# A change to a kernel

A Trainium2 kernel in raw Bass. Each change is traced through the code before it is run; then its result is given, and at the end why.

## The inputs

From the reference program:

~~~python
D_MODEL = 1024
BATCH = 1
SEQ = 2048
DEPTH = 1
DEC_BATCH = 8
DEC_SEQ = 1
PAST_LEN = 16384
PAGE_SIZE = 128
HEAD_DIM = 128
RET_HEADS = 4
RET_W = RET_HEADS * HEAD_DIM
MLA_HEADS = 4
MLA_NOPE = 128
MLA_ROPE = 64
MLA_V = 128
MLA_W = MLA_HEADS * MLA_V
Q_LORA = 384
KV_LORA = 256
MEM_HEADS = 4
MEM_W = MEM_HEADS * HEAD_DIM
N_MEM = 256
D_MIX = RET_W + MLA_W + MEM_W
RET_CHUNK = 128
Q_BLOCK = 128
ROPE_BASE = 10000.0
EPS = 1e-6
MLA_SCALE = (MLA_NOPE + MLA_ROPE) ** -0.5
MEM_SCALE = HEAD_DIM ** -0.5
IN_SIZES = (RET_W, RET_W, RET_W, Q_LORA, KV_LORA, MLA_ROPE, MEM_W, D_MIX)
D_IN = RET_W * 3 + Q_LORA + KV_LORA + MLA_ROPE + MEM_W + D_MIX
kernel_name = 'hybrid_retention_mla_memory_step'
_drawn_inputs = setup_inputs
def setup_inputs(seed: int = 0) -> dict:
    key = jax.random.key(seed)
    ks = jax.random.split(key, 24)
    f32 = jnp.float32
    N_PAGES = PAST_LEN // PAGE_SIZE
    n_used = DEC_BATCH * N_PAGES
    N_PHYS = n_used + n_used // 4
    nrm = lambda k, shape, scale: jax.random.normal(k, shape, f32) * scale
    gain = lambda k, shape: 1.0 + 0.02 * jax.random.normal(k, shape, f32)
    perm = jax.random.permutation(ks[6], N_PHYS)
    page_table = perm[:n_used].reshape(DEC_BATCH, N_PAGES).astype(jnp.int32)
    return {
        'x_prompt': nrm(ks[0], (BATCH, SEQ, D_MODEL), 1.0),
        'x_sample': nrm(ks[1], (DEC_BATCH, DEC_SEQ, D_MODEL), 1.0),
        'mem_prompt': nrm(ks[2], (BATCH, N_MEM, D_MODEL), 1.0),
        'cache_ckv': nrm(ks[3], (DEPTH, N_PHYS, PAGE_SIZE, KV_LORA), 1.0),
        'cache_kpe': nrm(ks[4], (DEPTH, N_PHYS, PAGE_SIZE, MLA_ROPE), 1.0),
        'page_table': page_table,
        'state_ret': nrm(ks[5], (DEPTH, DEC_BATCH, RET_HEADS, HEAD_DIM, HEAD_DIM), 0.1),
        'cache_mem_k': nrm(ks[7], (DEPTH, DEC_BATCH, N_MEM, MEM_HEADS, HEAD_DIM), 1.0),
        'cache_mem_v': nrm(ks[8], (DEPTH, DEC_BATCH, N_MEM, MEM_HEADS, HEAD_DIM), 1.0),
        'norm_g': gain(ks[9], (DEPTH, D_MODEL)),
        'w_in': nrm(ks[10], (DEPTH, D_MODEL, D_IN), D_MODEL ** -0.5),
        'ret_gn_g': gain(ks[11], (DEPTH, RET_W)),
        'mla_qnorm_g': gain(ks[12], (DEPTH, Q_LORA)),
        'w_uq': nrm(ks[13], (DEPTH, Q_LORA, MLA_HEADS, MLA_NOPE + MLA_ROPE), Q_LORA ** -0.5),
        'w_uk': nrm(ks[14], (DEPTH, KV_LORA, MLA_HEADS, MLA_NOPE), KV_LORA ** -0.5),
        'mla_kvnorm_g': gain(ks[15], (DEPTH, KV_LORA)),
        'w_uv': nrm(ks[16], (DEPTH, KV_LORA, MLA_HEADS, MLA_V), KV_LORA ** -0.5),
        'mem_norm_g': gain(ks[17], (DEPTH, D_MODEL)),
        'w_mem_kv': nrm(ks[18], (DEPTH, D_MODEL, 2 * MEM_W), D_MODEL ** -0.5),
        'w_out': nrm(ks[19], (DEPTH, D_MIX, D_MODEL), D_MIX ** -0.5),
        'final_norm_g': gain(ks[20], (D_MODEL,)),
    }
def setup_inputs(seed=0):
    import zlib
    import numpy as np
    out = dict(_drawn_inputs(seed))
    spreads = {}
    factors = {'cache_ckv': 8.0,
     'cache_kpe': 8.0,
     'ret_gn_g': 71.991,
     'mla_qnorm_g': 8.0,
     'mla_kvnorm_g': 8.994,
     'mem_norm_g': 23.714,
     'final_norm_g': 25.174,
     'cache_mem_k': 7.934,
     'cache_mem_v': 6.682}
    for name, (base, spread) in spreads.items():
        noise = np.random.default_rng([zlib.crc32(name.encode()), seed]).standard_normal(out[name].shape)
        drawn = base * np.exp(spread * noise) if base else spread * noise
        out[name] = __import__('jax').numpy.asarray(drawn.astype(out[name].dtype))
    for name, factor in factors.items():
        out[name] = (out[name] * factor).astype(out[name].dtype)
    return out
~~~

## The kernel

This version passes the check below. Parts that the changes do not touch are left out, as marked.

~~~python
from contextlib import ExitStack
import numpy as np
import concourse.bass as bass
from concourse import mybir
F32 = mybir.dt.float32
F32R = mybir.dt.float32r
I32 = mybir.dt.int32
ALU = mybir.AluOpType
ACT = mybir.ActivationFunctionType
AX_X = mybir.AxisListType.X
RMAX = bass.bass_isa.ReduceOp.max
P = 128
# ... lines 13 to 15 left out
PAST = 16384
PAGE = 128
# ... lines 18 to 31 left out
MLA_SCALE = float((HD + ROPE) ** -0.5)
MEM_SCALE = float(HD ** -0.5)
# ... lines 34 to 40 left out
class Room:
# ... lines 42 to 44 left out
    def sb(self, name, shape, dt=F32):
        return self.ctx.enter_context(self.nc.sbuf_tensor(f"{self.tag}_{name}", shape, dt))
    def ps(self, name, shape, dt=F32):
        return self.ctx.enter_context(self.nc.psum_tensor(f"{self.tag}_{name}", shape, dt))
    def sem(self, name):
        self.sems.append(self.nc.alloc_semaphore(f"{self.tag}_{name}"))
        return self.sems[-1]
# ... lines 52 to 54 left out
def linker(eng, sem):
    c = Count()
    def link(ins):
        ins.then_inc(sem, 1)
        eng.wait_ge(sem, c.up())
    link.count = c
    return link
def inverse_root(dve, link, v, r, a):
    link(dve.tensor_scalar(a.bitcast(I32), v.bitcast(I32), 1, None, ALU.logical_shift_right))
    link(dve.tensor_scalar(r.bitcast(I32), a.bitcast(I32), -1.0, float(0x5F3759DF), ALU.mult, ALU.add))
    for _ in range(3):
        link(dve.scalar_tensor_tensor(a, r, -0.5, r, ALU.mult, ALU.mult))
        link(dve.tensor_tensor(a, a, v, ALU.mult))
        link(dve.scalar_tensor_tensor(r, a, 1.5, r, ALU.add, ALU.mult))
def rms_scale(dve, link, x, square, stat, n):
    link(dve.tensor_tensor_reduce(out=square, in0=x, in1=x, scale=1.0, scalar=0.0, op0=ALU.mult, op1=ALU.add,
                                  accum_out=stat[:, 0:1]))
    link(dve.tensor_scalar(stat[:, 1:2], stat[:, 0:1], 1.0 / n, EPS, ALU.mult, ALU.add))
    inverse_root(dve, link, stat[:, 1:2], stat[:, 2:3], stat[:, 3:4])
def memory_keys_values(nc, t):
    with ExitStack() as ctx:
# ... lines 76 to 90 left out
        with nc.Block() as block:
            @block.sync
            def _(sp):
# ... lines 94 to 107 left out
            def _(dve):
                link = linker(dve, chain)
# ... lines 110 to 118 left out
            def _(act):
# ... lines 120 to 126 left out
            def _(pe):
# ... lines 128 to 169 left out
def project(nc, t):
    with ExitStack() as ctx:
# ... lines 172 to 179 left out
        with ExitStack() as ctx2:
# ... lines 181 to 198 left out
            with nc.Block() as block:
                @block.sync
                def _(sp):
# ... lines 202 to 210 left out
                def _(pool):
# ... lines 212 to 216 left out
                def _(dve):
                    link = linker(dve, chain)
# ... lines 219 to 223 left out
                    for g in range(GROUPS_X):
                        j = g % 2
                        dve.wait_ge(sum_ok, QUAD * (g + 1))
                        link(dve.tensor_scalar(stat[:, j, 0, :], total[:, QUAD * g:QUAD * (g + 1)], 1.0 / D, EPS,
                                               ALU.mult, ALU.add))
                        inverse_root(dve, link, stat[:, j, 0, :], stat[:, j, 1, :], stat[:, j, 2, :])
# ... lines 230 to 245 left out
                def _(act):
# ... lines 247 to 263 left out
                def _(pe):
# ... lines 265 to 295 left out
        with nc.Block() as block:
            @block.gpsimd
            def _(pool):
# ... lines 299 to 303 left out
            def _(sp):
# ... lines 305 to 343 left out
            def _(act):
# ... lines 345 to 374 left out
            def _(dve):
# ... lines 376 to 381 left out
                def rotate(n):
# ... lines 383 to 401 left out
                    dve.tensor_tensor(turned[:, y % 2, :, :], by_cos[:, :, :], by_sin[:, :, :], ALU.add).then_inc(turned_ok, 1)
# ... lines 403 to 422 left out
            def _(pe):
                for s, (kind, c0, w) in enumerate(STRIPES):
                    j = s % 2
                    pe.wait_ge(w_lo, s + 1)
                    for n in range(first_tile[s], first_tile[s + 1]):
# ... lines 428 to 431 left out
                        for k in range(KD):
                            for x, wt in ((xh, wh), (xh, wl), (xl, wh)):
                                flags = dict(start=(k == 0 and x is xh and wt is wh), stop=(k == KD - 1 and x is xl))
# ... lines 435 to 443 left out
                    for k in range(KD):
                        for x, wt in ((sh, wh), (sh, wl), (sl, wh)):
                            mm = pe.matmul(ps_row[:, j, 0:w], x[:, k, :], wt[:, j, k, 0:w],
                                           start=(k == 0 and x is sh and wt is wh), stop=(k == KD - 1 and x is sl))
# ... lines 448 to 450 left out
        self.sem = sem
# ... lines 452 to 458 left out
NORM = ("squares", "root", "norm")
TASKS = ("cqT", "ckvT", "qpe", "qnT", "knT", "val", "qaT", "qbT")
def prompt_latent_attention(nc, t):
    with ExitStack() as ctx:
# ... lines 463 to 538 left out
        with nc.Block() as block:
            @block.sync
            def _(sp):
# ... lines 542 to 577 left out
            def _(dve):
                link = linker(dve, chain)
# ... lines 580 to 590 left out
                def squares(b):
# ... lines 592 to 594 left out
                    for n, (x, w) in enumerate(((cq, QL), (ckv, KVL))):
                        link(dve.tensor_tensor_reduce(out=square[:, 0:w], in0=x, in1=x, scale=1.0, scalar=0.0, op0=ALU.mult,
                                                      op1=ALU.add, accum_out=stat[:, n:n + 1]))
                        link(dve.tensor_scalar(stat[:, 2 + n:3 + n], stat[:, n:n + 1], 1.0 / w, EPS, ALU.mult, ALU.add))
                def norm(b):
# ... lines 600 to 610 left out
                    link(dve.tensor_tensor(kpe[:, j, :], k_cos[:, :], k_sin[:, :], ALU.add))
                    link(dve.tensor_copy(k_parts[:, 0, :], kpe[:, j, :]))
                    dve.tensor_tensor(k_parts[:, 1, :], kpe[:, j, :], k_parts[:, 0, :], ALU.subtract).then_inc(normed, 1)
                def scores(u):
# ... lines 615 to 618 left out
                    for n, (c, w) in enumerate(chunks(u)):
# ... lines 620 to 622 left out
                        dve.tensor_tensor_reduce(out=row[:, s, c * P:(c + w) * P], in0=ps_s[:, (first_chunk[u] + n) % 3, 0:w * P],
                                                 in1=m, scale=1.0, scalar=-3.0e38, op0=ALU.add, op1=ALU.max,
# ... lines 625 to 628 left out
                def normalise(u):
                    s = u % ROWS
                    n = (u // HEADS + 1) * P
                    dve.wait_ge(exp_ok, u + 1)
                    link(dve.reciprocal(soft[:, s, 3:4], soft[:, s, 2:3]))
                    dve.tensor_scalar(row[:, s, 0:n], row[:, s, 0:n], soft[:, s, 3:4], None, ALU.mult).then_inc(row_ok, 1)
                def values(u):
                    if u + 2 < units:
                        normalise(u + 2)
                def task(k, b):
                    j = b % 2
                    if k == "qpe":
# ... lines 641 to 645 left out
                        link(dve.tensor_tensor(q_rot[:, :, :], q_cos[:, :, :], q_sin[:, :, :], ALU.add))
# ... lines 647 to 658 left out
                for what, n in order():
                    if what == "squares":
                        squares(n)
                    elif what == "root":
                        inverse_root(dve, link, stat[:, 2:4], stat[:, 4:6], stat[:, 6:8])
# ... lines 664 to 669 left out
                    elif what == "turn":
                        if n == 0:
                            normalise(0)
                            normalise(1)
# ... lines 674 to 676 left out
            def _(act):
# ... lines 678 to 734 left out
            def _(pe):
# ... lines 736 to 831 left out
def merge(nc, t):
    with ExitStack() as ctx:
# ... lines 834 to 865 left out
        with nc.Block() as block:
            @block.sync
            def _(sp):
# ... lines 869 to 912 left out
            def _(dve):
                for m in (gated_ok, lo_ok, h_ok, y_ok):
                    m.start(dve)
                STEPS = 2 + 11
# ... lines 917 to 925 left out
                def rows(b, i, j, w):
                    n = Count(b * STEPS)
                    def link(ins):
                        ins.then_inc(chain, 1)
                        dve.wait_ge(chain, n.up())
# ... lines 931 to 933 left out
                    dve.tensor_tensor(h[0:w, :], ps[0:w, j, :], x[0:w, j, :], ALU.add).then_inc(h_ok.sem, 1)
                    dve.wait_ge(h_ok.sem, h_ok.of(b))
                    dve.wait_ge(y_out[j], (i + 1) * 16)
                    link(dve.tensor_tensor_reduce(out=y[0:w, j, :], in0=h[0:w, :], in1=h[0:w, :], scale=1.0, scalar=0.0,
                                                  op0=ALU.mult, op1=ALU.add, accum_out=stat[0:w, 0:1]))
                    link(dve.tensor_scalar(stat[0:w, 1:2], stat[0:w, 0:1], 1.0 / D, EPS, ALU.mult, ALU.add))
                    inverse_root(dve, link, stat[0:w, 1:2], stat[0:w, 2:3], stat[0:w, 3:4])
# ... lines 941 to 959 left out
            def _(act):
# ... lines 961 to 990 left out
            def _(pe):
# ... lines 992 to 997 left out
                def body(b, i, j, w, first=False):
# ... lines 999 to 1002 left out
                    for c in range(JC):
                        if first and c % 2 == 0:
                            pe.wait_ge(w_ok, c // 2 + 1)
                        for a, wt in ((hi, wh), (hi, wl), (lo, wh)):
                            for n in range(2):
                                mm = pe.matmul(ps[0:w, j, n * 512:(n + 1) * 512], a[:, c, :], wt[:, c, n * 512:(n + 1) * 512],
                                               start=(c == 0 and a is hi and wt is wh), stop=(c == JC - 1 and a is lo))
# ... lines 1010 to 1016 left out
GP = 16
TPP = PAGE * GP // P
STEPS = DEC * PAST // (PAGE * GP)
# ... lines 1020 to 1025 left out
PER_SET = STEPS // SETS
# ... lines 1027 to 1030 left out
STRIDE = STEPS // BLOCKS
PIECES = ((0, 4), (4, 8), (8, 10))
def sample_attention_and_retention(nc, t):
    with ExitStack() as ctx:
        r = Room(nc, ctx, "sa")
        pages = r.sb("pages", [STEPS, GP], I32)
        pages_f = r.sb("pages_f", [STEPS, GP])
        pagesT = r.sb("pagesT", [GP, STEPS])
        spread = r.sb("spread", [GP, P])
        sub = r.sb("sub", [P, 1])
        index = r.sb("index", [P, STEPS], I32)
# ... lines 1042 to 1071 left out
         p_ps, p_ok, pv_ps, acc_ok, fin_dve, fin_pe, fin_act, out) = [
            r.sem(n) for n in ("consts acc_clear acc_in q_clear q_ok chain pages_ok index_ps index_ok t_ok s_ps low_ok exp_ok "
                               "p_ps p_ok pv_ps acc_ok fin_dve fin_pe fin_act out").split()]
        nat_in = [r.sem(f"nat_in{k}") for k in range(DEEP)]
        ckv_rows = t["cache_ckv"].rearrange("a n (s t) c -> (a n s) (t c)", s=SUB)
        kpe_rows = t["cache_kpe"].rearrange("a n (s t) c -> (a n s) (t c)", s=SUB)
        CONSTS = 7 + SETS + 3 * QUADS
        m = Room(nc, ctx, "rm")
        z = m.sb("z", [P, 2, 3 * W3])
        mq = m.sb("mq", [P, 2, HEADS, P])
        mkT = m.sb("mkT", [P, HEADS, NMEM])
        mv = m.sb("mv", [P, 2, W3])
        mask = m.sb("mask", [P, HEADS, P])
        gain = m.sb("gain", [P, HEADS])
        qT = m.sb("qT", [P, HEADS, P])
        kT = m.sb("kT", [P, HEADS, P])
        scT = m.sb("scT", [P, HEADS, P])
        state = m.sb("state", [P, HEADS, HD])
        stats = m.sb("stats", [P, HEADS, 6])
        mean_var = m.sb("mean_var", [P, HEADS, 2])
        var = m.sb("var", [P, HEADS])
        root = m.sb("root", [P, HEADS])
        tmp = m.sb("tmp", [P, HEADS])
        shift = m.sb("shift", [P, HEADS])
        normed = m.sb("normed", [P, HEADS, HD])
        bias = m.sb("bias", [P, HEADS])
        m_total = m.sb("total", [P, HEADS])
        m_inv = m.sb("inv", [P, HEADS])
        m_probs = m.sb("probs", [P, HEADS, NMEM])
        probsT = m.sb("probsT", [P, HEADS, 2, P])
        cat_r = m.sb("cat_r", [P, HEADS, P])
        cat_m = m.sb("cat_m", [P, HEADS, P])
        bank_a = m.ps("bank_a", [P, HEADS, P])
        bank_b = m.ps("bank_b", [P, HEADS, P])
        bank_m = m.ps("bank_m", [P, HEADS, NMEM])
        bank_c = bank_m[:, 0:2, :].rearrange("p a (c q) -> p (a c) q", c=2)
        (m_consts, qT_ps, kT_ps, mem_ps, st_ps, sc_ps, out_ps, pT_ps, pv_ps_m, rT_ps, qT_ok, kT_ok,
         bias_ok, exp_ok_m, scT_ok, inv_ok, pn_ok, state_ok, root_ok, pT_ok, cat_m_ok, normed_ok, cat_r_ok, state_out) = [
# ... lines 1110 to 1115 stand in the diff
        M_CONSTS = 5
        def begun(g, after):
            b, rest = divmod(g - after, STRIDE)
            return b if rest == 0 and 0 <= b < BLOCKS else None
        with nc.Block() as block:
            @block.sync
            def _(sp):
                for u in range(SETS):
                    sp.dma_start(pages[u * PER_SET:(u + 1) * PER_SET, :].rearrange("s (i k) -> s i k", i=QUADS),
                                 t["page_table"][u * QUADS:(u + 1) * QUADS, :].rearrange("i (s k) -> s i k", k=PAGES_SEEN))\
                      .then_inc(consts, 16)
                for to, of in ((spread[:, :], t["c_spread"]), (sub[:, :], t["c_sub"]), (ident[:, :], t["c_ident"]),
                               (fold[:, :, :].rearrange("p u n -> p (u n)"), t["c_fold"]),
                               (pull[:, :, :].rearrange("p i n -> p (i n)"), t["c_pull"]),
                               (low[:, 0, :], t["s_low"]),
                               (w_uv[:, :, :], t["w_uv"].rearrange("a (c p) h d -> p (a c) (h d)", p=P))):
                    sp.dma_start(to, of).then_inc(consts, 16)
                for i in range(QUADS):
                    for s in range(3):
                        sp.dma_start(q_in[i * QR:(i + 1) * QR, s, :, :],
                                     t["s_q"][:, s * HEADS * DEC:(s + 1) * HEADS * DEC].rearrange("(k c) n -> c k n", c=QR))\
                          .then_inc(consts, 16)
                sp.wait_ge(acc_clear, 1)
                for i in range(QUADS):
                    new = t["s_acc"].rearrange("a (u i n) -> a i u n", i=QUADS, n=VW)[:, i, :, :]
                    sp.dma_start(acc[i * HEADS:(i + 1) * HEADS, :, :], new.to_broadcast([HEADS, SETS, VW])).then_inc(acc_in, 16)
                for to, of in ((mkT[:, :, :].rearrange("p h m -> p (h m)"), t["s_mkT"]),
                               (mv[:, :, :], t["s_mv"].rearrange("(b p) n -> p b n", p=P)),
                               (mask[:, :, :].rearrange("p h q -> p (h q)"), t["c_ret_mask"]),
                               (state[:, :, :].rearrange("p h d -> p (h d)"), t["c_zero"])):
                    sp.dma_start(to, of).then_inc(m_consts, 16)
                sp.dma_start(gain[:, :], t["ret_gn_g"].rearrange("a (h d) -> d (a h)", d=HD), allow_slow_non_contiguous=True)\
                  .then_inc(m_consts, 16)
                def load(b):
                    if b >= 2:
                        sp.wait_ge(out_ps, b - 1)
                        sp.wait_ge(st_ps, b - 1)
                        sp.wait_ge(mem_ps, b - 1)
                        sp.wait_ge(qT_ps, b - 1)
                        sp.wait_ge(kT_ps, b - 1)
                    j, rows = b % 2, slice(b * P, (b + 1) * P)
                    sp.dma_start(z[:, j, :], t["s_zn"][rows, 0:3 * W3]).then_inc(z_in[j], 16)
                    sp.dma_start(mq[:, j, :, :], t["s_zt"][0:W3, rows].rearrange("(h p) q -> p h q", p=P)).then_inc(z_in[j], 16)
                def store(b):
                    sp.wait_ge(cat_m_ok, b + 1)
                    sp.dma_start(t["s_cat"][b, :, 2 * W3:], cat_m[:, :, :].rearrange("p h q -> p (h q)")).then_inc(cat_m_out, 16)
                    sp.wait_ge(cat_r_ok, b + 1)
                    sp.dma_start(t["s_cat"][b, :, 0:W3], cat_r[:, :, :].rearrange("p h q -> p (h q)")).then_inc(cat_r_out, 16)
                load(0)
                load(1)
                for b in range(BLOCKS):
                    if b + 2 < BLOCKS:
                        load(b + 2)
                    store(b)
                sp.wait_ge(state_ok, BLOCKS)
                sp.dma_start(t["new_ret_p"].rearrange("a b h d e -> d (a b h) e"), state[:, :, :]).then_inc(state_out, 16)
                sp.wait_ge(state_out, 16)
                sp.wait_ge(cat_m_out, 16 * BLOCKS)
                sp.wait_ge(cat_r_out, 16 * BLOCKS)
                sp.wait_ge(fin_dve, 5)
                sp.dma_start(t["s_cats"][:, HEADS * DEC:2 * HEADS * DEC], cats[:, :, :].rearrange("p h b -> p (h b)")).then_inc(out, 16)
# ... lines 1177 to 1184 stand in the diff
                    pool.indirect_dma_start(out=nat[:, g % DEEP, :, :].rearrange("p t c -> p (t c)"), out_offset=None,
                                            in_=ckv_rows, in_offset=where).then_inc(nat_in[g % DEEP], 16)
                    pool.indirect_dma_start(out=kp[:, g % DEEP, :, :].rearrange("p t c -> p (t c)"), out_offset=None,
                                            in_=kpe_rows, in_offset=where).then_inc(nat_in[g % DEEP], 16)
            @block.vector
            def _(dve):
                link = linker(dve, chain)
                dve.memset(acc[:, :, :].rearrange("p b n -> p (b n)"), 0.0).then_inc(acc_clear, 1)
                dve.memset(q32[:, :, :, :].rearrange("p u c n -> p (u c n)"), 0.0).then_inc(q_clear, 1)
                dve.memset(ps_o[:, :], 0.0)
                dve.memset(none[:, :], 0.0)
                dve.wait_ge(consts, 16 * CONSTS)
                dve.tensor_copy(pages_f[:, :], pages[:, :]).then_inc(pages_ok, 1)
                dve.wait_ge(q_clear, 1)
                for u in range(SETS):
                    for i in range(QUADS):
                        b = u * QUADS + i
                        part = slice(i * QR, (i + 1) * QR)
                        last = dve.tensor_copy(q32[part, u, :, i * HEADS:(i + 1) * HEADS],
                                               q_in[part, :, :, :].rearrange("p s k (h b) -> p (s k) h b", b=DEC)[:, :, :, b])
                last.then_inc(q_ok, 1)
                dve.wait_ge(index_ps, 1)
                dve.tensor_copy(pagesT[:, :], ps_s[0:GP, 0, 0:STEPS]).then_inc(pages_ok, 1)
                dve.wait_ge(index_ps, 2)
                dve.tensor_scalar(index[:, :], ps_s[:, 1, 0:STEPS], float(SUB), sub[:, :], ALU.mult, ALU.add).then_inc(index_ok, 1)
                dve.wait_ge(acc_in, 16 * QUADS)
                def turn(g, n):
                    k, s = g % DEEP, g % 2
                    a, z = PIECES[n]
                    if n == 0:
                        dve.wait_ge(nat_in[k], 32 * (g // DEEP + 1))
                        if g >= 2:
                            dve.wait_ge(s_ps, g - 1)
                    of = nat[:, k, :, a * QR:z * QR] if n < 2 else kp[:, k, :, :]
                    dve.transpose(turned[:, s, a:z, :, :].rearrange("p c x q -> p x c q"),
                                  of.rearrange("p x (c q) -> p x c q", q=QR)).then_inc(t_ok, 1)
                def new_low(g):
                    u, s = g // PER_SET, g % 2
                    dve.wait_ge(s_ps, g + 1)
                    if g >= 1:
                        dve.wait_ge(low_ok, g)
                    dve.tensor_tensor_reduce(out=negated[:, :], in0=ps_s[:, s, 0:TQ * QR], in1=none[:, :], scale=-1.0,
                                             scalar=low[:, s, u:u + 1], op0=ALU.add, op1=ALU.min,
                                             accum_out=low[:, 1 - s, u:u + 1]).then_inc(low_ok, 1)
                def add_up(g):
                    u, s = g // PER_SET, g % 2
                    dve.wait_ge(exp_ok, g + 1)
                    if g >= 1:
                        dve.wait_ge(acc_ok, g)
                    dve.scalar_tensor_tensor(acc[:, u, KVL:KVL + 1], acc[:, u, KVL:KVL + 1], ratio[:, s:s + 1], total[:, s:s + 1],
                                             ALU.mult, ALU.add)
                    dve.wait_ge(pv_ps, g + 1)
                    dve.scalar_tensor_tensor(acc[:, u, 0:KVL], acc[:, u, 0:KVL], ratio[:, s:s + 1], ps_o[:, 0:KVL],
                                             ALU.mult, ALU.add).then_inc(acc_ok, 1)
                def memory_top(b):
                    dve.wait_ge(mem_ps, b + 1)
                    if b >= 1:
                        dve.wait_ge(exp_ok_m, b)
                    dve.tensor_reduce(bias[:, :], bank_m[:, :, :], AX_X, ALU.min).then_inc(bias_ok, 1)
                def mask_scores(b):
                    dve.wait_ge(sc_ps, b + 1)
                    dve.tensor_tensor(scT[:, :, :], bank_a[:, :, :], mask[:, :, :], ALU.mult).then_inc(scT_ok, 1)
                def invert_total(b):
                    dve.wait_ge(exp_ok_m, b + 1)
                    if b >= 1:
                        dve.wait_ge(pn_ok, b)
                    dve.reciprocal(m_inv[:, :], m_total[:, :]).then_inc(inv_ok, 1)
                def new_state(b):
                    dve.wait_ge(out_ps, b + 1)
                    dve.wait_ge(st_ps, b + 1)
                    for h in range(HEADS):
# ... lines 1256 to 1261 stand in the diff
                    for h in range(HEADS):
                        last = dve.bn_aggr(mean_var[:, h, :], stats[:, h, :])
                    link(last)
                    link(dve.tensor_scalar(var[:, :], mean_var[:, :, 1], EPS, None, ALU.add))
# ... lines 1266 to 1274 stand in the diff
                        turn(g, 0)
                    if 1 <= g <= STEPS:
                        new_low(g - 1)
                    if begun(g, 2) is not None:
                        invert_total(begun(g, 2))
                    if g < STEPS:
                        turn(g, 1)
                    if g >= 2:
                        add_up(g - 2)
                    if begun(g, 1) is not None:
                        memory_top(begun(g, 1))
                    if begun(g, 2) is not None:
                        mask_scores(begun(g, 2))
                    if begun(g, 3) is not None:
                        new_state(begun(g, 3))
                        head_statistics(begun(g, 3))
                    if g < STEPS:
                        turn(g, 2)
                    if begun(g, 3) is not None:
                        head_roots(begun(g, 3))
                dve.wait_ge(acc_ok, STEPS)
                dve.tensor_copy(last_low[:, :], low[:, 0, :]).then_inc(fin_dve, 1)
                dve.wait_ge(fin_pe, 1)
                lowT = ps_s[0:SETS, 0, 0:P]
                link(dve.tensor_reduce(lowest[:, :], lowT.rearrange("u (j n) -> u n j", j=QUADS), AX_X, ALU.min))
                dve.tensor_tensor(below[:, :, :], lowest[:, :].unsqueeze(1).to_broadcast([SETS, QUADS, QR]),
                                  lowT.rearrange("u (j n) -> u j n", j=QUADS), ALU.subtract).then_inc(fin_dve, 1)
                dve.wait_ge(fin_pe, 2)
                link(dve.tensor_copy(weight[:, :], ps_s[:, 1, 0:SETS]))
                dve.tensor_tensor(acc[:, :, :], acc[:, :, :], weight[:, :].unsqueeze(2).to_broadcast([P, SETS, VW]), ALU.mult)\
                   .then_inc(fin_dve, 1)
                dve.wait_ge(fin_pe, 3)
                folded = bank_a[0:DEC * HEADS, :, :].rearrange("p h q -> p (h q)")
                link(dve.reciprocal(inv[:, :], folded[:, KVL:KVL + 1]))
                dve.tensor_scalar(lat[:, :], folded[:, 0:KVL], inv[:, :], None, ALU.mult).then_inc(fin_dve, 1)
                dve.wait_ge(fin_pe, 4)
                dve.tensor_copy(latT[:, :, :, :].rearrange("p c b h -> p (c b h)"), ps_p[:, 0:2 * DEC * HEADS]).then_inc(fin_act, 1)
                dve.wait_ge(fin_pe, 5)
                dve.tensor_copy(cats[:, :, :].rearrange("p h b -> p (h b)"), ps_s[:, 0, 0:HEADS * DEC]).then_inc(fin_dve, 1)
            @block.scalar
            def _(act):
# ... lines 1316 to 1354 left out
                        last = act.activation(m_probs[:, h, :], m_probs[:, h, :], ACT.Copy, scale=m_inv[:, h:h + 1])
                    last.then_inc(pn_ok, 1)
                def memory_turned(b, n):
                    act.wait_ge(pT_ps, 2 * b + n + 1)
                    if b >= 1:
                        act.wait_ge(pv_ps_m, b)
                    act.copy(probsT[:, 2 * n:2 * n + 2, :, :].rearrange("p h m q -> p (h m q)"),
                             bank_m[:, 2:4, :].rearrange("p h m -> p (h m)")).then_inc(pT_ok, 1)
                def memory_out(b):
                    act.wait_ge(pv_ps_m, b + 1)
                    if b >= 1:
                        act.wait_ge(cat_m_out, 16 * b)
                    act.copy(cat_m[:, :, :], bank_a[:, :, :]).then_inc(cat_m_ok, 1)
                def normalise(b):
                    act.wait_ge(root_ok, b + 1)
                    if b >= 1:
                        act.wait_ge(rT_ps, b)
                    for h in range(HEADS):
                        last = act.activation(normed[:, h, :], bank_c[:, h, :], ACT.Identity, bias=shift[:, h:h + 1],
                                              scale=root[:, h:h + 1])
                    last.then_inc(normed_ok, 1)
                def retention_out(b):
                    act.wait_ge(rT_ps, b + 1)
                    if b >= 1:
                        act.wait_ge(cat_r_out, 16 * b)
                    for h in range(HEADS):
                        last = act.activation(cat_r[:, h, :], bank_b[:, h, :], ACT.Copy, scale=gain[:, h:h + 1])
                    last.then_inc(cat_r_ok, 1)
                act.wait_ge(m_consts, 16 * M_CONSTS)
                for g in range(STEPS + 2):
                    if 1 <= g <= STEPS:
                        exp(g - 1)
                    if begun(g, 1) is not None:
                        queries(begun(g, 1))
                        keys(begun(g, 1))
                    if begun(g, 2) is not None:
                        memory_share(begun(g, 2))
                    if begun(g, 3) is not None:
# ... lines 1393 to 1406 stand in the diff
            def _(pe):
                pe.wait_ge(consts, 16 * CONSTS)
                pe.wait_ge(pages_ok, 1)
                pe.transpose(ps_s[0:GP, 0, 0:STEPS], pages_f[:, :], ident[0:STEPS, 0:STEPS]).then_inc(index_ps, 1)
                pe.wait_ge(pages_ok, 2)
                pe.matmul(ps_s[:, 1, 0:STEPS], spread[:, :], pagesT[:, :], start=True, stop=True).then_inc(index_ps, 1)
                pe.wait_ge(index_ok, 1)
                pe.wait_ge(q_ok, 1)
                def scores(g, n):
                    u, s = g // PER_SET, g % 2
                    a, z = PIECES[n]
                    pe.wait_ge(t_ok, 3 * g + n + 1)
                    if n == 0 and g >= 2:
                        pe.wait_ge(exp_ok, g - 1)
                    for c in range(a, z):
                        for j in range(QUADS):
                            mm = pe.matmul(ps_s[j * QR:(j + 1) * QR, s, 0:TQ * QR], q32[:, u, c, :],
                                           turned[:, s, c, j * TQ:(j + 1) * TQ, :].rearrange("p x q -> p (x q)"),
                                           start=(c == 0), stop=(c == CH - 1))
                    if n == len(PIECES) - 1:
                        mm.then_inc(s_ps, 1)
                def pull_probs(g):
                    s = g % 2
                    pe.wait_ge(exp_ok, g + 1)
                    if g >= 1:
                        pe.wait_ge(p_ok, g)
                    for x in range(TQ):
                        for i in range(QUADS):
                            mm = pe.matmul(ps_p[i * QR:(i + 1) * QR, x * QUADS * ROWS_Q:(x + 1) * QUADS * ROWS_Q],
                                           probs[:, s, x * QR:(x + 1) * QR], pull[:, i, :], start=True, stop=True)
                    mm.then_inc(p_ps, 1)
                def values(g):
                    s = g % 2
                    pe.wait_ge(p_ok, g + 1)
                    if g >= 1:
                        pe.wait_ge(acc_ok, g)
                    for x in range(TQ):
# ... lines 1444 to 1447 left out
                def turn_queries_keys(b):
                    pe.wait_ge(z_in[b % 2], (b // 2 + 1) * 32)
                    if b >= 1:
                        pe.wait_ge(cat_m_ok, b)
                        pe.wait_ge(cat_r_ok, b)
                    for h in range(HEADS):
                        mm = pe.transpose(bank_a[:, h, :], z[:, b % 2, h * HD:(h + 1) * HD], ident[:, :])
                    mm.then_inc(qT_ps, 1)
                    for h in range(HEADS):
                        mm = pe.transpose(bank_b[:, h, :], z[:, b % 2, W3 + h * HD:W3 + (h + 1) * HD], ident[:, :])
                    mm.then_inc(kT_ps, 1)
# ... lines 1459 to 1477 left out
                def retention_values(b):
                    pe.wait_ge(scT_ok, b + 1)
                    pe.wait_ge(exp_ok_m, b + 1)
                    if b >= 1:
                        pe.wait_ge(state_ok, b)
                    for h in range(HEADS):
                        pe.matmul(bank_c[:, h, :], scT[:, h, :], z[:, b % 2, 2 * W3 + h * HD:2 * W3 + (h + 1) * HD],
                                  start=True, stop=False)
                        mm = pe.matmul(bank_c[:, h, :], qT[:, h, :], state[:, h, :], start=False, stop=True)
                    mm.then_inc(out_ps, 1)
                def turn_memory(b, n):
                    pe.wait_ge(pn_ok, b + 1)
                    if n == 1:
                        pe.wait_ge(pT_ok, 2 * b + 1)
                    halves = bank_m[:, 2:4, :].rearrange("p h (m q) -> p h m q", m=2)
                    for h in range(2):
                        for x in range(2):
                            mm = pe.transpose(halves[:, h, x, :], m_probs[:, 2 * n + h, x * P:(x + 1) * P], ident[:, :])
                    mm.then_inc(pT_ps, 1)
                def memory_values(b):
                    pe.wait_ge(pT_ok, 2 * b + 2)
                    for h in range(HEADS):
                        for n in range(2):
                            mm = pe.matmul(bank_a[:, h, :], mv[:, n, h * HD:(h + 1) * HD], probsT[:, h, n, :],
                                           start=(n == 0), stop=(n == 1))
                    mm.then_inc(pv_ps_m, 1)
                def turn_retention(b):
                    pe.wait_ge(normed_ok, b + 1)
                    pe.wait_ge(state_ok, b + 1)
                    for h in range(HEADS):
                        mm = pe.transpose(bank_b[:, h, :], normed[:, h, :], ident[:, :])
                    mm.then_inc(rT_ps, 1)
                pe.wait_ge(m_consts, 16 * M_CONSTS)
                for g in range(STEPS + 2):
                    if g < STEPS:
                        scores(g, 0)
                    if 1 <= g <= STEPS:
# ... lines 1515 to 1522 stand in the diff
                        turn_memory(begun(g, 3), 1)
                    if g < STEPS:
# ... lines 1525 to 1532 stand in the diff
                        turn_memory(begun(g, 2), 0)
# ... lines 1534 to 1540 stand in the diff
                pe.transpose(ps_s[:, 1, 0:SETS], share[:, :, :].rearrange("u j n -> u (j n)"), ident[0:SETS, 0:SETS])\
                  .then_inc(fin_pe, 1)
                pe.wait_ge(fin_dve, 3)
                for u in range(SETS):
                    mm = pe.matmul(bank_a[0:DEC * HEADS, :, :].rearrange("p h q -> p (h q)")[:, 0:VW], fold[:, u, :], acc[:, u, :], start=(u == 0), stop=(u == SETS - 1))
                mm.then_inc(fin_pe, 1)
                pe.wait_ge(fin_dve, 4)
                for c in range(2):
                    mm = pe.transpose(ps_p[:, c * DEC * HEADS:(c + 1) * DEC * HEADS], lat[:, c * P:(c + 1) * P],
                                      ident[0:DEC * HEADS, 0:DEC * HEADS])
                mm.then_inc(fin_pe, 1)
                pe.wait_ge(fin_act, 2)
                for h in range(HEADS):
                    for c in range(2):
                        mm = pe.matmul(ps_s[:, 0, h * DEC:(h + 1) * DEC], w_uv[:, c, h * HD:(h + 1) * HD], latT[:, c, :, h],
                                       start=(c == 0), stop=(c == 1))
                mm.then_inc(fin_pe, 1)
MT = NMEM // P
def sample_prepare(nc, t):
    with ExitStack() as ctx:
        r = Room(nc, ctx, "sp")
        zs = r.sb("zs", [DEC, D_IN])
        rot = r.sb("rot", [DEC, 2 * HD + 2 * ROPE])
        ident = r.sb("ident", [P, P])
        pick = r.sb("pick", [P, HEADS, P])
        one_row = r.sb("one_row", [DEC, DEC, P])
        gains = r.sb("gains", [DEC, QL + KVL])
        w_uq = r.sb("w_uq", [P, 3, HEADS * (HD + ROPE)])
        w_uk = r.sb("w_uk", [P, 2, HEADS, HD])
        state = r.sb("state", [P, DEC, HEADS, HD])
        gn = r.sb("gn", [HEADS * DEC, HD])
        mem_k = r.sb("mem_k", [P, DEC, MT, W3])
        mem_v = r.sb("mem_v", [P, DEC, MT, W3])
        square = r.sb("square", [P, QL])
        stat = r.sb("stat", [P, 8])
        cqn = r.sb("cqn", [DEC, QL])
        ckvx = r.sb("ckvx", [DEC, VW])
        kpx = r.sb("kpx", [DEC, 2, ROPE])
# ... lines 1579 to 1598 left out
        mean_var = r.sb("mean_var", [HEADS * DEC, 2])
# ... lines 1600 to 1608 left out
        G = [float(1.0 - 2.0 ** (-5.0 - h)) for h in range(HEADS)]
        with nc.Block() as block:
            @block.sync
            def _(sp):
# ... lines 1613 to 1645 left out
            def _(dve):
                link = linker(dve, chain)
# ... lines 1648 to 1651 left out
                def rotate(x, h, d, c, s, out_view):
# ... lines 1653 to 1659 left out
                    return dve.tensor_tensor(out_view, cos[:, 0:h, 0:d], sin[:, 0:h, 0:d], ALU.add)
# ... lines 1661 to 1666 left out
                for n, (x, w) in enumerate(((cq, QL), (ckv, KVL))):
                    link(dve.tensor_tensor_reduce(out=square[0:DEC, 0:w], in0=x, in1=x, scale=1.0, scalar=0.0, op0=ALU.mult,
                                                  op1=ALU.add, accum_out=stat[0:DEC, n:n + 1]))
                    link(dve.tensor_scalar(stat[0:DEC, 2 + n:3 + n], stat[0:DEC, n:n + 1], 1.0 / w, EPS, ALU.mult, ALU.add))
                inverse_root(dve, link, stat[0:DEC, 2:4], stat[0:DEC, 4:6], stat[0:DEC, 6:8])
# ... lines 1672 to 1678 left out
                link(dve.tensor_scalar(qk[:, HEADS:, :], qk[:, HEADS:, :], float(HD ** -0.5), None, ALU.mult))
# ... lines 1680 to 1711 left out
                hand(dve.tensor_reduce(low0[:, :], kept[:, :, :], AX_X, ALU.add))
                dve.wait_ge(st_in, 16)
                for b in range(DEC):
                    dve.wait_ge(pe_go, 7 + b)
                    for h in range(HEADS):
                        last = dve.scalar_tensor_tensor(state[:, b, h, :], state[:, b, h, :], G[h],
                                                        bank[4 + b % 2][:, h * HD:(h + 1) * HD], ALU.mult, ALU.add)
# ... lines 1719 to 1723 left out
                link(dve.bn_aggr(mean_var[:, :], bn[:, :]))
                link(dve.tensor_scalar(stat[0:w, 0:1], mean_var[:, 1:2], EPS, None, ALU.add))
                inverse_root(dve, link, stat[0:w, 0:1], stat[0:w, 1:2], stat[0:w, 2:3])
                link(dve.tensor_scalar(ret_n[:, :], bank[0][0:w, 0:HD], mean_var[:, 0:1], stat[0:w, 1:2], ALU.subtract, ALU.mult))
                hand(dve.tensor_tensor(ret_g[:, :], ret_n[:, :], gn[:, :], ALU.mult))
                dve.wait_ge(mk_in, 16)
                for b in range(DEC):
# ... lines 1731 to 1735 left out
                    link(dve.tensor_reduce(sm[:, :, b, :], kq[:, :, :].rearrange("p m (h d) -> p m h d", h=HEADS), AX_X, ALU.add))
# ... lines 1737 to 1744 left out
            def _(act):
# ... lines 1746 to 1756 left out
            def _(pe):
# ... lines 1758 to 1836 left out
def shape_tables():
# ... lines 1838 to 1849 left out
    mask = g[None, :, None] ** (-float(P)) * (i[:, None, None] <= i[None, None, :])
# ... lines 1851 to 1891 left out
def kernel(**inputs):
# ... lines 1893 to 1899 left out
    return tuple(r.results[0][name] for name, _ in OUTPUTS)
~~~

## The check

Each version is built for the chip and then run in the instruction-level simulator with its race detector on. The run must end, and the outputs must be finite and agree with the reference within bounds. A version can fail by a data race, a semaphore race, a deadlock, NaN or inf, wrong values, a read of memory that it has not written, or a refusal by the build. The simulator fills memory that was never written with NaN and refuses most reads of bytes that still belong to an earlier tile.

## Change 1, to the kernel above

~~~diff
--- before.py
+++ after.py
@@ -1110,6 +1110,7 @@
             m.sem(n) for n in ("consts qT_ps kT_ps mem_ps st_ps sc_ps out_ps pT_ps pv_ps rT_ps qT_ok kT_ok "
                                "bias_ok exp_ok scT_ok inv_ok pn_ok state_ok root_ok pT_ok cat_m_ok normed_ok cat_r_ok "
                                "state_out").split()]
+        guess_ok, newton = m.sem("guess_ok"), m.sem("newton")
         z_in = [m.sem(f"z_in{j}") for j in range(2)]
         cat_r_out, cat_m_out = m.sem("cat_r_out"), m.sem("cat_m_out")
         S_DEC = [float(np.float32((1.0 - 2.0 ** (-5.0 - h)) ** P)) for h in range(HEADS)]
@@ -1177,8 +1178,22 @@
                 sp.wait_ge(out, 16)
             @block.gpsimd
             def _(pool):
+                link = linker(pool, newton)
+                def roots(b):
+                    pool.wait_ge(guess_ok, b + 1)
+                    for _ in range(3):
+                        link(pool.tensor_tensor(tmp[:, :], root[:, :], root[:, :], ALU.mult))
+                        link(pool.tensor_tensor(tmp[:, :], tmp[:, :], var[:, :], ALU.mult))
+                        link(pool.tensor_scalar(tmp[:, :], tmp[:, :], -0.5, 1.5, ALU.mult, ALU.add))
+                        link(pool.tensor_tensor(root[:, :], root[:, :], tmp[:, :], ALU.mult))
+                    link(pool.tensor_tensor(shift[:, :], mean_var[:, :, 0], root[:, :], ALU.mult))
+                    pool.tensor_scalar(shift[:, :], shift[:, :], -1.0, None, ALU.mult).then_inc(root_ok, 1)
                 pool.wait_ge(index_ok, 1)
-                for g in range(STEPS):
+                for g in range(STEPS + 3):
+                    if begun(g, 7) is not None:
+                        roots(begun(g, 7))
+                    if g >= STEPS:
+                        continue
                     if g >= DEEP:
                         pool.wait_ge(pv_ps, g - DEEP + 1)
                     where = bass.IndirectOffsetOnAxis(ap=index[:, g:g + 1], axis=0)
@@ -1256,6 +1271,8 @@
                         last = dve.scalar_tensor_tensor(state[:, h, :], state[:, h, :], S_DEC[h], bank_b[:, h, :], ALU.mult, ALU.add)
                     last.then_inc(state_ok, 1)
                 def head_statistics(b):
+                    if b >= 1:
+                        dve.wait_ge(root_ok, b)
                     for h in range(HEADS):
                         last = dve.bn_stats(stats[:, h, :], bank_c[:, h, :])
                     link(last)
@@ -1266,9 +1283,9 @@
                 def head_roots(b):
                     if b >= 1:
                         dve.wait_ge(normed_ok, b)
-                    inverse_root(dve, link, var[:, :], root[:, :], tmp[:, :])
-                    dve.scalar_tensor_tensor(shift[:, :], mean_var[:, :, 0], -1.0, root[:, :], ALU.mult, ALU.mult)\
-                       .then_inc(root_ok, 1)
+                    link(dve.tensor_scalar(tmp.bitcast(I32)[:, :], var.bitcast(I32)[:, :], 1, None, ALU.logical_shift_right))
+                    dve.tensor_scalar(root.bitcast(I32)[:, :], tmp.bitcast(I32)[:, :], -1.0, float(0x5F3759DF), ALU.mult, ALU.add)\
+                       .then_inc(guess_ok, 1)
                 dve.wait_ge(m_consts, 16 * M_CONSTS)
                 for g in range(STEPS + 2):
                     if g < STEPS:
@@ -1393,14 +1410,15 @@
                         memory_turned(begun(g, 3), 0)
                     if begun(g, 4) is not None:
                         memory_out(begun(g, 4))
-                        retention_out(begun(g, 4))
+                        normalise(begun(g, 4))
                     if 1 <= g <= STEPS:
                         copy_probs(g - 1)
                     if begun(g, 1) is not None:
                         memory_exp(begun(g, 1))
                     if begun(g, 3) is not None:
                         memory_turned(begun(g, 3), 1)
-                        normalise(begun(g, 3))
+                    if begun(g, 4) is not None:
+                        retention_out(begun(g, 4))
                 act.wait_ge(fin_dve, 2)
                 act.activation(share[:, :, :], below[:, :, :], ACT.Exp, scale=1.0).then_inc(fin_act, 1)
             @block.tensor
@@ -1515,8 +1533,6 @@
                         pull_probs(g - 1)
                     if g < STEPS:
                         scores(g, 1)
-                    if begun(g, 0) is not None:
-                        turn_queries_keys(begun(g, 0))
                     if begun(g, 1) is not None:
                         add_to_state(begun(g, 1))
                     if begun(g, 3) is not None:
@@ -1525,8 +1541,11 @@
                         scores(g, 2)
                     if 1 <= g <= STEPS:
                         values(g - 1)
+                    if begun(g, 4) is not None:
+                        turn_retention(begun(g, 4))
                     if begun(g, 0) is not None:
                         memory_scores(begun(g, 0))
+                        turn_queries_keys(begun(g, 0))
                     if begun(g, 1) is not None:
                         retention_scores(begun(g, 1))
                     if begun(g, 2) is not None:
@@ -1534,7 +1553,6 @@
                         retention_values(begun(g, 2))
                     if begun(g, 3) is not None:
                         memory_values(begun(g, 3))
-                        turn_retention(begun(g, 3))
                 pe.wait_ge(fin_dve, 1)
                 pe.transpose(ps_s[0:SETS, 0, 0:P], last_low[:, :], ident[:, :]).then_inc(fin_pe, 1)
                 pe.wait_ge(fin_act, 1)
~~~

### Trace

1. Hunks in order.
 - Semaphores `guess_ok`, `newton` are added in Room `m`.
 - Pool gets `link`, `roots(b)` (reads `root`, `var`, `mean_var`; writes `tmp`, `root`, `shift`; increments `newton`, `root_ok`) and the loop `range(STEPS + 3)` with `begun(g, 7)`; iterations past `STEPS` skip the gathers.
 - `head_statistics` waits on `root_ok`.
 - `head_roots` keeps only the integer guess and increments `guess_ok`.
 - ACT: `normalise` moves from offset 3 to offset 4, before `copy_probs`; `retention_out` moves to the end of the iteration.
 - PE: `turn_queries_keys` moves behind `memory_scores`; `turn_retention` moves from offset 3 to offset 4, before `memory_scores`.

2. Constants. `STEPS = DEC * PAST // (PAGE * GP)` = 8 * 16384 / 2048 = 64. The line defining `BLOCKS` is left out. The prompt has SEQ = 2048 rows and each block takes `rows = slice(b * P, (b + 1) * P)` with P = 128, so full coverage means 16 blocks and `STRIDE = STEPS // BLOCKS` = 4. Cross-check with the base: the last offset-4 call is at g = 60 + 4 = 64, inside `range(STEPS + 2)`, whose last g is 65. The values agree.

3. New semaphores. `guess_ok` is incremented once per block by DVE and waited on by Pool at b + 1. `newton` is incremented 4*3 + 1 = 13 times per block, each followed by its own wait through `linker`, whose count continues across blocks. The last `tensor_scalar` increments only `root_ok`. No wait can be met by another engine's increment.

4. Operands on Pool. `root`, `tmp`, `var`, `shift`, `mean_var` are all SBUF tensors from `m.sb`; none is PSUM, which GpSimd cannot touch. The ops are fp32 elementwise multiply and tensor_scalar. `shift[:, :]` is written by a linked instruction before the in-place negate reads it. The guess writes `root.bitcast(I32)[:, :]` on the tensor itself rather than on an access pattern; the builder's handling of that form is not visible in the printed lines, and no fault follows from them.

5. Arithmetic. Per round: tmp = root², tmp = tmp*var, tmp = 1.5 - 0.5*tmp, root = root*tmp. That is the same Newton step as `inverse_root` gives. shift = -mean*root, as before. Values match up to rounding.

6. Could DVE overwrite `var`, `mean_var` or `tmp` while Pool works on block b? `head_statistics(b+1)` opens with `dve.wait_ge(root_ok, b)` in its own numbering, so block 1 waits for 1, the completion of `roots(0)`. `head_roots(b+1)` follows that on DVE, so `tmp` is covered too. `root` and `shift` are also read by ACT. `head_roots(b)` waits `normed_ok` >= b before writing `root`, and Pool writes `shift` only after the resulting `guess_ok`. Closed.

7. Is the guess complete before Pool reads it? `guess_ok` is attached to the producing DVE instruction, and `link` orders the shift before it. Closed.

8. Bank reuse. `bank_c` is the first two heads' columns of `bank_m`, 512 fp32 or one bank. `normalise(0)` now reads it at ACT g = 4. PE at g = 4 runs `turn_retention(0)`, which waits `normed_ok` >= 1, and only then `memory_scores(1)` writes `bank_m`. Meanwhile `turn_memory(0, 1)` at g = 3 writes `bank_m[:, 2:4, :]`, the other bank. `turn_retention` writes `bank_b` after `state_ok` >= 1, so the DVE read of `bank_b` is done. `turn_queries_keys(1)` waits `cat_m_ok` and `cat_r_ok` >= 1 before overwriting `bank_a` and `bank_b`. These are ordered.

9. Does the new PE and ACT order lock in a middle trip? Take b = 0 at g = 4. ACT does `normalise(0)` before `copy_probs(3)`, and PE reaches `turn_retention(0)` after `values(3)`, which needs `copy_probs(3)`. ACT's `normalise(0)` needs only `root_ok` >= 1, hence Pool. After it, `copy_probs(3)` releases `values(3)`, PE does `turn_retention(0)`, and `retention_out(0)` at the end of ACT's g = 4 finds `rT_ps`. `turn_queries_keys(1)` comes after that on PE. No cycle there.

10. Pool's arrival at `roots(0)`: it sits at g = 7, so Pool first passes g = 6, with `pool.wait_ge(pv_ps, 6 - DEEP + 1)`. Before `normalise(0)` completes, PE can have finished `values(2)`, so `pv_ps` = 3. That wait passes if DEEP is at least 4. `DEEP` is defined in a left-out line, so this point stays undecided. The gather for g = 7 comes after `roots(0)`, and DVE reaches `head_roots(0)` at its own g = 3, needing only gathers up to 3, so that direction closes.

11. Last trips of the Pool loop. `range(STEPS + 3)` is g = 0..66. `begun(g, 7)` computes divmod(g - 7, 4). At g = 7 it gives b = 0, at g = 35 b = 7, at g = 63 divmod(56, 4) = (14, 0), so b = 14. At g = 64, 65, 66 it gives (14, 1), (14, 2), (14, 3), all None. b = 15 needs g = 67, which is outside the range. `roots(15)` is never issued, and `root_ok` ends at 15.

12. Who waits for the sixteenth? ACT at g = 64: `begun(64, 4)` = 15, so `normalise(15)` executes `act.wait_ge(root_ok, b + 1)` with 16. The old increment in `head_roots` has been removed, and Pool holds the only remaining `root_ok` increment. ACT stops there, so `copy_probs(63)` never runs. PE then waits for `p_ok` >= 64 in `values(63)`, DVE's `add_up(63)` waits for `pv_ps` >= 64, and SP's `store(15)` waits for `cat_r_ok` >= 16. The kernel cannot end.

13. The other loops were also followed at the end: ACT and PE offset-4 calls reach g = 64 inside 0..65, and DVE's `head_roots(15)` at g = 63 runs, so `guess_ok` reaches 16 with nobody taking the last one. Only the Pool bound is one short.

14. Weighing: steps 3 to 9 found no race or wrong value that comes before. Step 11 is certain on every schedule, given 16 blocks; step 10 would only hang earlier. The forecast is a deadlock, with ACT waiting for ever on `root_ok` >= 16.

Verdict before the run: it deadlocks (chance of passing: 3 in 100).

### Result

The version deadlocked.

~~~text
DeadlockException: Deadlock detected!
simulate(): machine quiescent with 15 timeline(s) still parked — deadlock:
  The program has branches, so an instruction said to be still to come may never run.
  Core 0: ACT is stuck at I-12399 (EventSemaphore, just before kernel.py:1390): rm_root_ok (Sem143) is 15 and must be >= 16. Everything found on this core that adds to it has ru
~~~

## Trying a fix

Steps 11 and 12 found this fault. The message, cut after "has ru", has ACT stuck with `rm_root_ok` at 15, needing 16: the wait in `normalise(15)`. `begun(g, 7)` gives 15 only at g = 67, so Pool's loop needs the bound `STEPS + 4`; no other printed bound is short.

~~~diff
--- before.py
+++ after.py
@@ -1190,5 +1190,5 @@
                     pool.tensor_scalar(shift[:, :], shift[:, :], -1.0, None, ALU.mult).then_inc(root_ok, 1)
                 pool.wait_ge(index_ok, 1)
-                for g in range(STEPS + 3):
+                for g in range(STEPS + 4):
                     if begun(g, 7) is not None:
                         roots(begun(g, 7))
~~~

At g = 67 Pool issues `roots(15)`; `guess_ok` reaches 16 from DVE at g = 63, so `root_ok` reaches 16 and ACT can finish. The added trip issues no gather, because `g >= STEPS` still continues. The remaining risk: `memory_scores` now precedes the `z_in` wait in `turn_queries_keys`, and whether it has its own wait stands in left-out lines. The run gave no race, which favours a pass. Chance of passing: 85 in 100.

The patched version passed the check.

The run confirms that the longer Pool loop lets the kernel end with correct outputs and no race; the patched version was not run on a chip. The patch cures the fault and gives up neither an overlap nor a part of the change. Offset 7 in `begun(g, 7)` was another place: offset 6 puts block 15 at g = 66, inside the old bound. The pass also removes the forecast's doubt about `memory_scores` and `z_in` for this check.

## Why change 1 failed

The rule comes from the code: a semaphore wait ends only if enough increments are issued. Before the change, `head_roots` on DVE issued the last `root_ok` increment at offset 3, which fits inside a loop of `STEPS + 2` trips. The move to Pool took a larger offset without a bound to match.

A chip would hang too. The Trainium skill's page "Debugging Trainium Hangs" names an unsatisfiable semaphore wait as a usual cause. That was not run.

The trace in hindsight. Steps 11 and 12 decided it, and they hold.

Step 2 inferred 16 blocks because the `BLOCKS` line is left out; the message's numbers fit that count. Step 10 left `DEEP` undecided. Fifteen `roots` completed, and the patched version passed with the same offset 7, so Pool's early waits do not lock. Step 4's doubt about `root.bitcast(I32)[:, :]` is settled as well, since the failing version built and the patched version passed. In step 12, the tie from `copy_probs(63)` to `p_ok` rests on a body that is left out.

To carry over. When a pipelined stage moves to another engine's loop or takes another offset, compute the trip on which the last block falls due and compare it with that loop's own bound, especially if the stage becomes the only incrementer of a semaphore.
